# A change to a kernel

A Trainium2 kernel in raw Bass. Each change is traced through the code before it is run; then its result is given, and at the end why.

## The inputs

From the reference program:

~~~python
D_MODEL = 1024
BATCH = 1
SEQ = 512
DEPTH = 2
HEAD_DIM = 64
ROPE_THETA = 10000.0
EPS = 1e-6
N_MIXERS = 2
DIL_GROUPS = ((128, 1), (512, 4), (2048, 16))
N_DIL_GROUPS = len(DIL_GROUPS)
DIL_HEADS = D_MODEL // HEAD_DIM
DIL_WIDTH = DIL_HEADS * HEAD_DIM
DIL_IN = 3 * N_DIL_GROUPS * DIL_WIDTH + DIL_WIDTH
DIFF_HEADS = D_MODEL // HEAD_DIM // 2
DIFF_QK_DIM = HEAD_DIM
DIFF_V_DIM = 2 * HEAD_DIM
DIFF_WIDTH = DIFF_HEADS * DIFF_V_DIM
DIFF_QK_WIDTH = 2 * DIFF_HEADS * DIFF_QK_DIM
DIFF_IN = 2 * DIFF_QK_WIDTH + 2 * DIFF_WIDTH
Q_BLOCK = 128
N_DIL_LAYERS = (DEPTH + 1) // 2
N_DIFF_LAYERS = DEPTH // 2
DEPTH_2 = 1
CHUNK = 64
A_HEADS = 8
A_HEAD_DIM = 64
A_WIDTH = A_HEADS * A_HEAD_DIM
IDX_HEADS = 4
IDX_DIM = 64
TOPK_MAX = 256
REL_BUCKETS = 32
REL_MAX_DIST = 128
SSM_GROUPS = 16
SSM_GROUP_CH = 16
SSM_WIDTH = SSM_GROUPS * SSM_GROUP_CH
SSM_STATE = 64
DT_MIN = 0.001
DT_MAX = 0.1
MEM_TOKENS = 256
MEM_HEADS = 4
MEM_HEAD_DIM = 64
N_BRANCHES = 3
FFN_DIM = 2816
def setup_inputs(seed=0):
    out = dict(first_inputs(seed))
    for name, value in second_inputs(seed + 1).items():
        if name != "x":
            out[name + "_2"] = value
    return out
def setup_inputs(seed=0):
    import zlib
    import numpy as np
    out = dict(_drawn_inputs(seed))
    spreads = {}
    factors = {'diff_lambda_q2': 5.868,
     'diff_lambda_k2': 8.0,
     'ffn1_norm_2': 8.0,
     'mix_norm_2': 8.0,
     'a_q_gain_2': 8.0,
     'a_k_gain_2': 8.0,
     'rel_bias_2': 3.227,
     'ssm_lambda_re_2': 64.0,
     'ssm_lambda_im_2': 44.008,
     'ssm_log_dt_2': 48.264,
     'ssm_b_re_2': 62.32,
     'ssm_b_im_2': 62.656,
     'ssm_c_re_2': 63.424,
     'ssm_c_im_2': 62.68,
     'mem_norm_2': 8.0,
     'm_q_gain_2': 8.0,
     'm_k_gain_2': 8.0,
     'ffn2_norm_2': 22.655,
     'final_norm_2': 7.751,
     'diff_lambda_q1': 6.932,
     'diff_lambda_k1': 8.0}
    for name, (base, spread) in spreads.items():
        noise = np.random.default_rng([zlib.crc32(name.encode()), seed]).standard_normal(out[name].shape)
        drawn = base * np.exp(spread * noise) if base else spread * noise
        out[name] = __import__('jax').numpy.asarray(drawn.astype(out[name].dtype))
    for name, factor in factors.items():
        out[name] = (out[name] * factor).astype(out[name].dtype)
    return out
~~~

## The kernel

This version passes the check below. Parts that the changes do not touch are left out, as marked.

~~~python
import math
from collections import Counter, namedtuple
from contextlib import ExitStack
import numpy as np
import concourse.bass as bass
from concourse import mybir
P = 128
D = 1024
S = 512
NT = S // P
KC = D // P
KP = 2
# ... lines 13 to 15 left out
HD = 64
# ... lines 17 to 28 left out
TOPK = min(256, S // 4)
# ... lines 30 to 34 left out
AX = mybir.AxisListType
# ... lines 36 to 60 left out
NCH = S // CH
# ... lines 62 to 73 left out
class Plan:
# ... lines 75 to 77 left out
        self.bank = [0] * 8
        self.use_of = {}
# ... lines 80 to 82 left out
        self.parts = ((), (), (), ())
# ... lines 84 to 87 left out
    def job(self, kind, *at, banks=()):
        n = self.count[kind]
        self.count[kind] += 1
        use = tuple(self.fill(b) for b in banks)
        self.use_of[kind, n] = use
        self.jobs.append(Job(kind, at, n, use))
        return use
# ... lines 95 to 107 left out
    def panel(self, kind, w, c0, cols, form, at=(), K=KC, src="x", k_first=0, halves=1, after=(), base=0, late=((),) * 4,
              wide=(), look=(2, 2, 2), look_at=(0, 0, 0), order=None, needs=None):
        parted = src in ("x", "hidden")
        pi, n = len(self.panels), self.count["panel", kind]
        self.count["panel", kind] += 1
        use = tuple(self.fill(base + b) for b in range(4))
        if needs is not None:
            pass
        elif src != "x":
            needs = (after,) * 4
        elif form == "feature":
            needs = (tuple(v for part in self.parts for v in part),) * 4
        else:
            needs = self.parts
        self.panels.append(Panel(kind, at, n, w, cols, K, form, src, use, needs, base, late))
        for first in range(0, K, 2 * KP):
            s, last = len(self.steps), first + 2 * KP >= K
            pieces = [self.piece(w, k_first + k, min(KP, K - k), c0, cols, parted, halves, wide[k // KP] if wide else None)
                      for k in (first, first + KP) if k < K]
            if last:
                end = (f"filled{base + 3}", use[3])
            else:
                self.n_step += 1
                end = ("stepped", self.n_step)
            m = first // (2 * KP)
            self.steps.append(Step(pi, pieces, first, last, end, len(self.pieces) + look[m], look_at[m]))
            for b in range(4 if order is None else 0):
                self.job("mac", s, b)
                yield MAC_TIME if parted else RAW_TIME
        for m, b, *half in order or ():
            self.job("mac", len(self.steps) + -K // (2 * KP) + m, b, *half)
            yield MAC_TIME if parted else RAW_TIME
    def tile_parts(self, kind, n, b=None):
        b = 4 + 2 * (n % 2) if b is None else b
        use = self.job(kind, n, b, banks=(b, b + 1))
        self.parts = self.parts[:n] + (((f"drained{b + 1}", use[1]),),) + self.parts[n + 1:]
def interleave(main, side, ratio=1.0, finish=True):
# ... lines 145 to 153 left out
def chain(*streams):
    for stream in streams:
        yield from stream
def both(a, b):
    live = [a, b]
    while live:
        room = 0.0
        for stream in list(live):
            try:
                room += next(stream)
            except StopIteration:
                live.remove(stream)
        yield room
def spread(main, side):
    room = 0.0
    for wanted in side:
        room += wanted
        while room > 0.0:
            room -= next(main, room)
    for _ in main:
        pass
def run_all(stream):
    for _ in stream:
        pass
def norm_input(plan):
    needs = [(), (), (), ()]
    main = plan.panel("v", "dil_w_in", 6 * D, 512, "tile", at=(0,), look_at=(3, 0), needs=needs)
    def tile(n):
        plan.tile_parts("norm_tile", n)
    def lower(n):
        plan.job("lower", n, 4 + 2 * (n % 2))
        needs[n] = plan.parts[n]
# ... lines 186 to 210 left out
BY_TILE = [(m, b) for b in range(4) for m in range(2)]
BY_HALF = [(m, b) for pair in ((0, 1), (2, 3)) for m in range(2) for b in pair]
TURN_BANKS = (4, 4, 6, 4)
def finish_layer(plan, w, next_name, following, form):
    main = plan.panel("y", w, 512, 512, "tile", at=(1,), base=4, wide=(0, 1, 2, 4), look=(6, 4), order=BY_TILE)
# ... lines 216 to 239 left out
    needs = [plan.parts[0], plan.parts[1], (), ()] if form == "tile" else [plan.parts[0] + plan.parts[1], (), (), ()]
# ... lines 241 to 249 left out
    if form == "tile":
        needs[2:] = plan.parts[2:]
    else:
        needs[1] = plan.parts[2] + plan.parts[3]
    if next_name:
        plan.job("gain", next_name)
    return behind
def norm_under(plan, main, lead, spare, next_name, following, form):
    def products(stream, n):
        for _ in range(n):
            next(stream)
    def ready(n):
        return f"drained{n}", plan.panels[at].use[n]
    products(main, lead + spare)
    at = len(plan.panels) - 1
    plan.job("norm_square", 0, ready(0))
    for n in range(1, NT):
        products(main, 1)
        if n > 1:
            plan.tile_parts("norm_tile", n - 2)
        plan.job("norm_scale", n - 1)
        products(main, spare - 1)
        if n > 1:
            plan.job("lower", n - 2, 4 + 2 * (n % 2))
        plan.job("norm_square", n, ready(n))
    needs = [plan.parts[0], plan.parts[1], (), ()] if form == "tile" else [plan.parts[0] + plan.parts[1], (), (), ()]
    behind = following(plan, needs)
    products(behind, 1)
    plan.tile_parts("norm_tile", 2)
    plan.job("norm_scale", 3)
    plan.job("lower", 2, 4)
    products(behind, 1 if form == "tile" else 4)
    plan.tile_parts("norm_tile", 3)
    plan.job("lower", 3, 6)
    if form == "tile":
# ... lines 285 to 291 stand in the diff
        yield from plan.panel("gate", w, c0 + c * 512, 512, "tile", at=(layer, c))
def dilated_layer(plan, begun):
    w = "dil_w_in"
    def projections(u):
        g, hf = u // 2, u % 2
        c = g * D + hf * 512
        if u == 0:
            yield from begun
        elif g < 2:
            yield from plan.panel("v", w, 6 * D + c, 512, "group" if g else "tile", at=(u,))
        yield from plan.panel("rope", w, c, 512, "feature", at=("q", u))
        yield from plan.panel("rope", w, 3 * D + c, 512, "feature", at=("k", u))
# ... lines 304 to 307 left out
        for m, _ in enumerate(plan.panel("vt", w, 6 * D + c, 512, "feature", at=(u,))):
            if m >= 4:
                turns.append(m - 4)
            while len(turns) > 1:
                plan.job("v_turn", u, turns.pop(0), banks=(6,))
            yield
        plan.job("v_turn", u, turns.pop(0), banks=(6,))
    def attention(u):
        g = u // 2
        for slot in range(4 * 4 + 5):
            p, r = divmod(slot, 4)
            if r == 0:
                if p >= 2:
                    plan.job("d_values", u, 2 * p - 3, banks=(7,))
                if 1 <= p <= 4:
                    plan.job("d_turn", u, 2 * p - 2, banks=(6,))
                if p < 4:
                    plan.job("d_score", u, p, 0, banks=(4, 5))
                    if g:
                        plan.job("d_exp", u, 2 * p)
            elif r == 1:
                if p and g == 0:
                    plan.job("d_rest", u, 2 * p - 2, banks=(6,))
                if p < 4 and g == 0:
                    plan.job("d_score", u, p, 1, banks=(4, 5))
# ... lines 333 to 359 left out
    needs = [(), (), (), ()]
    main = plan.panel("y", "dil_w_out", 0, 512, "tile", at=(0,), look=(2, 6), look_at=(2, 0), needs=needs)
# ... lines 362 to 381 left out
def differential_layer(plan):
# ... lines 383 to 427 left out
    def turn_head(h):
        return ((f"drained{4 + h % 4}", plan.job("o_turn", h, banks=(4 + h % 4,))[0]),)
# ... lines 430 to 434 left out
    plan.parts = (sum(ready, ()),) * NT
    late = [(), (), (), ()]
    main = plan.panel("y", "diff_w_out", 0, 512, "tile", at=(0,), late=late, look=(2, 6))
# ... lines 438 to 444 left out
    plan.parts = ((), (), (), ())
# ... lines 446 to 452 left out
def feed_forward(plan, w_in, w_out, side=iter(()), begun=None):
    for lot, chunks in enumerate((range(0, FH), range(FH, FC))):
# ... lines 455 to 465 left out
        for c in range(2 - lot):
            run_all(plan.panel("down", w_out, c * 512, 512, "tile", at=(c,), K=len(chunks), src="hidden", k_first=chunks[0],
                               needs=first_made, late=all_made, look=(2, 3, 4) if lot else (2, 2, 2)))
    return last_down(plan, w_out, all_made)
def before_hybrid(plan):
# ... lines 471 to 491 left out
    for n in range(2):
# ... lines 493 to 495 left out
        plan.job("mem_keys", n, banks=(6,))
        yield
    plan.job("bias_table", banks=(4, 5))
    yield
    plan.job("coefficients")
    for i in range(COEF_PARTS):
# ... lines 502 to 504 left out
        if i % 2 and i >= 3:
            plan.job("bias_head", (i - 3) // 2, banks=(6,))
# ... lines 507 to 513 left out
    for f in range(2):
        plan.job("k_make", f, banks=(4, 5))
# ... lines 516 to 520 left out
    for f in range(4):
        plan.job("p_turn", f, banks=(4 + f % 2,))
        yield
def first_kept(plan, needs):
    return plan.panel("keep", "w_in", 964, 512, "tile", at=("u",), needs=needs, look=(2, 2), look_at=(0, 2), order=BY_HALF)
def hybrid(plan, begun):
# ... lines 527 to 533 stand in the diff
            plan.job("qi_turn", j, banks=(6 + j,))
            yield 1.0
    def turn_q():
        for j in range(4):
            plan.job("q_turn", j, banks=(5 + j % 2,))
            yield 0.5
    def memory_heads():
        for n in range(NT + 2):
            if n < NT:
                plan.job("m_score", n, banks=(5, 6))
            yield 2.0
            if 1 <= n <= NT:
                plan.job("m_turn", n - 1, banks=(7, 4))
            yield 2.0
            if n >= 2:
                plan.job("m_values", n - 2, banks=(7,))
# ... lines 550 to 564 stand in the diff
        plan.job("choose_first")
        plan.job("s_mask", *jobs[0])
        yield FIRST_ROOM
        for n in range(N + 2):
            wait = 0.8 + 0.3 * jobs[min(n, N - 1)][0]
            if n < N:
                plan.job("s_score", *jobs[n], banks=(5, 6))
            if n + 1 < N:
                plan.job("s_mask", *jobs[n + 1])
            yield wait
            if 1 <= n <= N:
                plan.job("s_turn", *jobs[n - 1], banks=(7, 6))
            yield wait
            if n >= 2:
                b, j = jobs[n - 2]
                plan.job("s_values", b, j, banks=(4,) if j == 0 else ())
                if j == 3:
                    yield 0.5
                    plan.job("s_back", b, banks=(5,))
            yield wait
    def state_begin():
# ... lines 586 to 588 left out
        for r in range(2):
            plan.job("ss_turn", r, banks=(4,))
            yield 1.0
        for j in range(2):
            plan.job("qm_turn", j, banks=(6 + j,))
            yield 0.5
    def state_space():
        for comp in range(2):
            plan.job("ss_in", comp, banks=(4,))
            yield 1.0
        for k in range(6):
            plan.job("ss_scan", k)
# ... lines 601 to 607 stand in the diff
            plan.job("q_scale", f)
        for half in range(2):
            plan.job("ss_back", half, banks=(4,))
            yield 1.0
            plan.job("gelu_a", half)
            yield 2.0
            plan.job("gelu_b", half)
            yield 1.0
    def merges():
        after = (("drained5", plan.use_of["m_back", NT - 1][0]),)
        for c in range(2):
            yield from plan.panel("merge", "w_o_m", c * 512, 512, "feature", at=(2, c), K=2, src="qm", after=after)
        for c in range(2):
            plan.job("fetch", 2 + c)
            yield from plan.panel("fold", "w_glu", D + c * 512, 512, "feature", at=(c,), K=2, src="y", after=(("gelu_made", 2),))
            yield from plan.panel("glu", "w_glu", c * 512, 512, "feature", at=(c,), K=2, src="y")
    def gates():
        for n, c in enumerate((4, 5, 2, 3, 0, 1)):
            if n == 5:
                plan.job("fetch", 0)
                plan.job("fetch", 1)
            yield from plan.panel("tanh", w, 1476 + c * 512, 512, "feature", at=(c,))
    run_all(begun)
    plan.job("qm_norm")
# ... lines 632 to 644 stand in the diff
    plan.job("begin")
    dilated_layer(plan, norm_input(plan))
    run_all(finish_layer(plan, "dil_w_out", None, first_values, "tile"))
# ... lines 648 to 654 stand in the diff
    for _ in range(4):
        next(main)
    at = len(plan.panels) - 1
    for n in range(NT):
        for _ in range(2):
            next(main)
# ... lines 661 to 671 left out
def program(nc, I, out):
    ctx = ExitStack()
    with ctx:
# ... lines 675 to 691 left out
        gain_row = sb("gain_row", [P, D])
# ... lines 693 to 697 left out
        bank = [ctx.enter_context(nc.psum_tensor(f"bank{i}", [P, 512], F32)) for i in range(8)]
# ... lines 699 to 703 left out
        plan = make_plan()
        jobs, panels, steps, pieces, use_of = plan.jobs, plan.panels, plan.steps, plan.pieces, plan.use_of
        filled = [sem(f"filled{b}") for b in range(8)]
# ... lines 707 to 713 left out
        v_step, a_step = sem("v_step"), sem("a_step")
# ... lines 715 to 735 left out
        def tile(a, i):
            return a[:, i * P:(i + 1) * P]
        ident = const("ident")
# ... lines 739 to 741 left out
        at = [0]
# ... lines 743 to 748 left out
        at = [4 * S]
        mix = carve(at, 2, D)
        at = [2 * 2 * 4 * S]
# ... lines 752 to 755 left out
        at = [0]
# ... lines 757 to 759 left out
        at = [after_rope]
        E, f_pt, O, rowv = carve(at, 2, 2, S), carve(at, 2, S), carve(at, NT, D), carve(at, 4 * HD)
        o_sq, subln, o_rms = arena[:, ARENA - KEPT:ARENA - KEPT + 512], small[:, 211:212], small[:, 16:48]
        d_scores = [d_scores[:, 0, :], d_scores[:, 1, :], gain_row[:, 0:896]]
        E = [E[:, 0], E[:, 1], gain_row.rearrange("p (a b) -> p a b", a=2)]
        f_stat, neg_lam, lam2, inv_den = small[:, 256:268], small[:, 208:209], small[:, 209:211], small[:, 216:224]
        at = [2 * FH * S]
# ... lines 767 to 776 left out
        at = [after_ff + 2304]
# ... lines 778 to 787 left out
            return coef[:, 8 * i:8 * i + 8]
        powers = [(c8(10 + 3 * k), c8(11 + 3 * k), c8(12 + 3 * k)) for k in range(9)]
        hank, bias = [W_state.rearrange("p c g n -> p (c g n)")[:, 1024 * i:1024 * i + 1024].rearrange("p (a b) -> p a b", a=2) for i in range(2)]
        at = [0]
        merged = carve(at, KC, S)
# ... lines 793 to 799 stand in the diff
        assert at[0] <= after_ff
        at = [0]
        qiT, proj_q, kiT = carve(at, 2, S), carve(at, NT, 512), carve(at, S)
        assert at[0] <= KC * S
        proj_qm = gate_temp.rearrange("p a (b c) -> p (a b) c", b=2)
        yT = U.rearrange("p (h a) b -> p h (a b)", h=2)
        at = [after_ff]
        sel, _ = carve(at, 1280), carve(at, 0)
        z2 = carve(at, 2, S)
        at = [after_ff + 2304]
        h_pt = carve(at, 2, 2, S)
        uc_flat, X = carve(at, 2048), carve(at, 2, 8, NCH)
        assert at[0] <= ARENA - KEPT
        u_rows = X.rearrange("p a b c -> p (a b c)").rearrange("p (n c) -> p n c", n=NT)
# ... lines 814 to 818 left out
        bias_sel = consts[:, v_lo:v_lo + 2048].rearrange("p (a h n) -> p a h n", a=2, h=2)
# ... lines 820 to 822 left out
        m_max, m_den, s_max, s_den = small[:, 16:24], small[:, 24:40], small[:, 56:60], small[:, 40:56]
# ... lines 824 to 851 left out
        selected, limits_set = sem("selected"), sem("limits_set")
        hank_landed = [sem(f"hank_landed{i}") for i in range(2)]
        bias_masked, s_maxed, s_exped = sem("bias_masked"), sem("s_maxed"), sem("s_exped")
        u_stored, u_landed, u_ordered = sem("u_stored"), sem("u_landed"), sem("u_ordered")
# ... lines 856 to 861 left out
        folded_made, merged_made, merged_rounded, merged_parts = (
            sem("folded_made"), sem("merged_made"), sem("merged_rounded"), sem("merged_parts"))
# ... lines 864 to 867 left out
        def place(s, b, half=0):
# ... lines 869 to 897 left out
        def tensor_program(T):
# ... lines 899 to 996 left out
            def f_score(job, u, hh, i):
                buf, nk = u % 2, (i + 1) * P
# ... lines 999 to 1093 left out
            def m_turn(job, i):
                T.wait_ge(drained[6], use_of["m_score", i][1])
                for kb, tb in enumerate((7, 4)):
                    empty(tb, job.use[kb])
                    for n in range(4):
                        ins = T.transpose(tile(bank[tb], n), m_work[:, i % 2, n, kb * P:(kb + 1) * P], ident)
                    ins.then_inc(filled[tb], 1)
            def m_values(job, i):
# ... lines 1102 to 1104 left out
                for n in range(4):
                    h = 2 * (n % 2) + n // 2
                    for kb in range(2):
                        ins = T.matmul(bank[7][:, h * HD:(h + 1) * HD], tile(h_pt[:, i % 2, kb, :], n), mv[:, kb, h * HD:(h + 1) * HD],
                                       start=(kb == 0), stop=(kb == 1))
                ins.then_inc(filled[7], 1)
            def m_back(job, i):
                T.wait_ge(drained[7], use_of["m_values", i][0])
                empty(5, job.use[0])
                for j in range(2):
                    ins = T.transpose(tile(bank[5], j), tile(o_mem[:, i % 2, :], j), ident)
                ins.then_inc(filled[5], 1)
            def i_score(job, b, j):
                nk = (b + 1) * P
# ... lines 1119 to 1124 left out
                for c in range(2):
                    rows = slice(64 * c, 64 * c + 64)
                    T.matmul(bank[5 + c][:, 0:nk], tile(qiT[rows, j, :], b), kiT[rows, 0:nk], start=True, stop=True).then_inc(filled[5 + c], 1)
            def s_score(job, b, j):
                nk = (b + 1) * P
# ... lines 1130 to 1134 left out
                for c in range(2):
                    rows = slice(64 * c, 64 * c + 64)
                    T.matmul(bank[5 + c][:, 0:nk], tile(qaT[rows, j, :], b), kaT[rows, 0:nk], start=True, stop=True).then_inc(filled[5 + c], 1)
            def s_turn(job, b, j):
                T.wait_ge(s_exped, job.n + 1)
                for c in range(2):
# ... lines 1141 to 1147 stand in the diff
                    T.wait_ge(drained[7 - c], use_of["s_turn", job.n][c])
                if j == 0:
                    empty(4, job.use[0])
                for c in range(2):
                    h = 2 * j + c
                    for k in range(b + 1):
                        ins = T.matmul(bank[4][:, h * HD:(h + 1) * HD], tile(h_pt[:, job.n % 2, c, :], k), VK[:, k, :], start=(k == 0), stop=(k == b))
                if j == 3:
                    ins.then_inc(filled[4], 1)
            def s_back(job, b):
                T.wait_ge(drained[4], use_of["s_values", 4 * b][0])
                empty(5, job.use[0])
                for j in range(4):
# ... lines 1161 to 1168 stand in the diff
                    ins = T.transpose(bank[4][:, i * NCH:(i + 1) * NCH], u_by_group[:, g * P:(g + 1) * P], const("ident", NCH)[:, 0:NCH])
                ins.then_inc(filled[4], 1)
            def ss_in(job, comp):
                if comp == 0:
                    T.wait_ge(drained[4], use_of["ss_turn", 1][0])
# ... lines 1174 to 1178 left out
            def ss_out(job, f):
# ... lines 1180 to 1185 left out
                for i in range(4):
# ... lines 1187 to 1190 left out
                    for comp in range(2):
                        for h, b in enumerate((4, 7)):
                            ins = T.matmul(o_[h], X[rows[h], comp, pair, :], V_out[rows[h], comp, pair, GC:], start=False, stop=comp == 1)
                            if i == 3 and comp == 1:
                                ins.then_inc(filled[b], 1)
            def ss_back(job, half):
# ... lines 1197 to 1200 left out
                for s in range(CH):
                    ins = T.transpose(bank[4][:, s * NCH:(s + 1) * NCH], UC[:, s, half * P:(half + 1) * P], const("ident", NCH)[:, 0:NCH])
# ... lines 1203 to 1298 left out
        def vector_program(V):
# ... lines 1300 to 1317 left out
            def consume(p, o):
# ... lines 1319 to 1358 left out
                elif p.kind == "merge":
# ... lines 1360 to 1365 left out
                    if branch == 2:
                        V.scalar_tensor_tensor(merged[:, chunk, :], g, 1.0, psum, ALU.add, ALU.mult).then_inc(drained[o], 1)
                    else:
                        V.scalar_tensor_tensor(g, g, 1.0, psum, ALU.add, ALU.mult).then_inc(drained[o], 1)
                        V.wait_ge(drained[o], p.use[o])
                        V.tensor_tensor(merged[:, chunk, :], merged[:, chunk, :], g, ALU.add).then_inc(parts_added, 1)
                        V.wait_ge(merged_rounded, chunk + 1)
                        V.tensor_tensor(xl[:, chunk, :], merged[:, chunk, :], xh[:, chunk, :].bitcast(F32), ALU.subtract).then_inc(merged_parts, 1)
# ... lines 1374 to 1380 left out
                elif p.kind == "glu":
# ... lines 1382 to 1386 left out
                    V.tensor_tensor(merged[:, chunk, :], merged[:, chunk, :], g, ALU.add).then_inc(merged_made, 1)
# ... lines 1388 to 1409 left out
            def d_score(job, u, p, half):
# ... lines 1411 to 1413 left out
                for c in range(2):
# ... lines 1415 to 1417 left out
                    if g == 0:
# ... lines 1419 to 1421 left out
                        if half:
                            V.wait_ge(drained[b], job.use[c])
                            V.tensor_reduce(st[:, 0:1, hh, ROW - 1], sc[:, 0:P], AX.X, ALU.max, negate=True)
                            V.tensor_reduce(st[:, 1:4, hh, ROW - 1], sc[:, P:896].rearrange("p (a b) -> p a b", a=3),
                                            AX.X, ALU.max, negate=True).then_inc(d_scored, 1)
                    else:
                        m = const("mask_causal")[:, 384:512] if g == 1 else const("mask_16")
                        V.scalar_tensor_tensor(sc[:, 0:512].rearrange("p (a b) -> p a b", a=NT), bank[b][:, :].rearrange("p (a b) -> p a b", a=NT),
                                               HD ** -0.5, m.unsqueeze(1).to_broadcast([P, NT, P]), ALU.mult, ALU.add).then_inc(drained[b], 1)
                        V.wait_ge(drained[b], job.use[c])
                        V.tensor_reduce(st[:, :, hh, ROW - 1], sc[:, 0:512].rearrange("p (a b) -> p a b", a=NT), AX.X, ALU.max,
                                        negate=True).then_inc(d_scored, 1)
# ... lines 1434 to 1437 left out
            def mix_ratio(n):
# ... lines 1439 to 1443 left out
                V.tensor_reduce(mins[i], H[:, :, :, ROW - 1].rearrange("p g h -> p h g"), AX.X, ALU.min).then_inc(v_step, own.up())
                V.wait_ge(v_step, own.n)
                V.tensor_tensor(by_g(corr[i]), mins[i].unsqueeze(1).to_broadcast([P, 3, DIL_HEADS]), H[:, :, :, ROW - 1], ALU.subtract).then_inc(corr_made, 1)
            def mix_weight(n):
# ... lines 1448 to 1451 left out
                V.tensor_reduce(mins[i], dens[i].rearrange("p (g h) -> p h g", g=3), AX.X, ALU.add).then_inc(v_step, own.up())
# ... lines 1453 to 1456 left out
            def mix_scale(n):
                H, b = heads_of(n), n % 2
                V.wait_ge(weights_made, n + 1)
                for g, k in ((0, DIL_HEADS), (1, ACT_HEADS)) if n else ((0, DIL_HEADS), (1, DIL_HEADS), (2, DIL_HEADS)):
                    w = corr[b][:, g * 16:g * 16 + k].unsqueeze(2).to_broadcast([P, k, HD])
                    V.tensor_tensor(H[:, g, 0:k, 0:HD], H[:, g, 0:k, 0:HD], w, ALU.mult).then_inc(heads_scaled, 1)
            def mix_sum(n):
# ... lines 1464 to 1470 left out
                V.tensor_tensor(m, H[:, 0, :, 0:HD], H[:, 1, :, 0:HD], ALU.add).then_inc(v_step, own.up())
                V.wait_ge(v_step, own.n)
                V.tensor_tensor(m, m, H[:, 2, :, 0:HD], ALU.add).then_inc(heads_mixed, 1)
# ... lines 1474 to 1477 left out
            def lambda_():
                V.wait_ge(row_landed, 48)
                for m in range(2):
                    a = 2 * m * HD
                    V.tensor_tensor(rowv[:, a:a + HD], rowv[:, a:a + HD], rowv[:, a + HD:a + 2 * HD], ALU.mult).then_inc(v_step, own.up())
# ... lines 1483 to 1491 left out
            def f_score(job, u, hh, i):
                s, nk = job.n % 3, (i + 1) * P
# ... lines 1494 to 1498 left out
                V.tensor_reduce(f_stat[:, 4 * s:4 * s + 2], E[s][:, :, 0:nk], AX.X, ALU.max, negate=True).then_inc(f_scored, 1)
            def f_combine(job, u, hh, i):
                s, nk = job.n % 3, (i + 1) * P
# ... lines 1502 to 1509 left out
                V.scalar_tensor_tensor(E[s][:, 0, 0:nk], E[s][:, 1, 0:nk], den[:, 1:2], E[s][:, 0, 0:nk], ALU.mult, ALU.add).then_inc(f_combined, 1)
# ... lines 1511 to 1530 left out
            def head_means(a, stat, tmp):
                V.tensor_tensor(tmp, a, a, ALU.mult).then_inc(v_step, own.up())
                V.wait_ge(v_step, own.n)
                V.tensor_reduce(stat, tmp, AX.X, ALU.add).then_inc(v_step, own.up())
                V.wait_ge(v_step, own.n)
                V.tensor_scalar(stat, stat, 1.0 / HD, EPS, ALU.mult, ALU.add).then_inc(head_meaned, heads_meaned.up())
                return heads_meaned.n
            def head_scale(a, stat, n, made_):
                V.wait_ge(head_rstd_made, n)
                V.tensor_tensor(a, a, stat.unsqueeze(2).to_broadcast([P, stat.shape[-1], HD]), ALU.mult).then_inc(made_, 1)
# ... lines 1541 to 1649 left out
                V.tensor_tensor(t, const("ident", GC)[:, 0:GC].unsqueeze(1).to_broadcast([GC, 16, GC]),
                                param("ssm_d")[0:GC].unsqueeze(2).to_broadcast([GC, 16, GC]), ALU.mult).then_inc(v_step, own.up())
# ... lines 1652 to 1660 left out
            def i_score(job, b, j):
                nk = (b + 1) * P
                score = choose[:, 0:nk]
                if b > 1 and j == 0:
                    V.wait_ge(selected, b - 1)
                for c in range(2):
                    pb, h = 5 + c, 2 * j + c
                    rel = choose[:, 1024 + c * 512:1024 + c * 512 + nk]
                    V.wait_ge(filled[pb], job.use[c])
                    V.tensor_scalar(rel if h else score, bank[pb][:, 0:nk], 0.0, w_idx[:, 4 * b + h:4 * b + h + 1], ALU.max,
                                    ALU.mult).then_inc(drained[pb], 1)
                    if h:
                        V.wait_ge(drained[pb], job.use[c])
                        if h > 1:
                            V.wait_ge(v_step, i_at[0])
                        V.tensor_tensor(score, score, rel, ALU.add).then_inc(v_step, own.up())
                        i_at[0] = own.n
                if j:
                    V.wait_ge(v_step, i_at[0])
                    V.tensor_tensor(score[:, nk - P:nk], score[:, nk - P:nk], const("mask_limit"), ALU.add).then_inc(v_step, own.up())
                    i_at[0] = own.n
            i_at = [0]
            def i_top(b):
                score, best = choose[:, 0:(b + 1) * P], small[:, 216:224]
                V.wait_ge(v_step, i_at[0])
# ... lines 1686 to 1688 left out
                i_at[0] = own.n
            def m_score(job, i):
                nm = m_max[:, 4 * (i % 2):4 * (i % 2) + 4]
                for c in range(2):
                    V.wait_ge(filled[5 + c], job.use[c])
                    V.tensor_reduce(nm[:, 2 * c:2 * c + 2], bank[5 + c][:, :].rearrange("p (a b) -> p a b", a=2), AX.X, ALU.max,
                                    negate=True).then_inc(v_step, own.up())
                V.wait_ge(v_step, own.n)
                V.tensor_scalar(nm, nm, HD ** -0.5, None, ALU.mult).then_inc(m_maxed, 1)
            def m_values(job, i):
# ... lines 1699 to 1704 left out
                V.tensor_tensor(o_mem[:, i % 2, :].rearrange("p (j c d) -> p j c d", j=2, c=2),
                                bank[7][:, 0:256].rearrange("p (j c d) -> p j c d", j=2, c=2),
                                den.rearrange("p (c j) -> p j c", c=2).unsqueeze(3).to_broadcast([P, 2, 2, HD]), ALU.mult).then_inc(drained[7], 1)
            def s_score(job, b, j):
                m, nk = job.n % 2, (b + 1) * P
# ... lines 1710 to 1726 stand in the diff
                    use = use_of["s_values", 4 * b][0]
                    V.wait_ge(filled[4], use)
                    V.reciprocal(den, den).then_inc(v_step, own.up())
                    V.wait_ge(v_step, own.n)
                    if b:
                        V.wait_ge(filled[5], use_of["s_back", b - 1][0])
                    V.tensor_tensor(o_tok.rearrange("p (h d) -> p h d", h=8), bank[4][:, :].rearrange("p (h d) -> p h d", h=8),
                                    den.unsqueeze(2).to_broadcast([P, 8, HD]), ALU.mult).then_inc(drained[4], 1)
            def ss_scan(k):
                sh = 1 << k
                n = NCH - sh
                past, now = X[:, :, :, 0:n], X[:, :, :, sh:NCH]
# ... lines 1739 to 1756 left out
            def gelu_a(half):
                y, z = yT[:, half, :], X[:, half].rearrange("p a b -> p (a b)")
# ... lines 1759 to 1764 left out
            def gelu_b(half):
                y, z = yT[:, half, :], X[:, half].rearrange("p a b -> p (a b)")
                V.wait_ge(gelu_tanhed, half + 1)
                V.scalar_tensor_tensor(y, z, 1.0, y, ALU.add, ALU.mult).then_inc(gelu_made, 1)
            for job in jobs:
# ... lines 1770 to 1780 left out
                elif kind in ("norm_tile", "out_tile"):
# ... lines 1782 to 1788 left out
                    V.scalar_tensor_tensor(dst, x[:, n, :], norm_rstd[:, 4 + n:5 + n], gain_row[:, :], ALU.mult, ALU.mult).then_inc(normed, 1)
# ... lines 1790 to 1799 left out
                elif kind == "d_values":
                    u, hh = a
                    V.wait_ge(filled[7], job.use[0])
                    V.tensor_copy(stage[:, u % 2, :, hh, 0:HD], bank[7][:, 0:NT * HD].rearrange("p (a b) -> p a b", a=NT)).then_inc(drained[7], 1)
# ... lines 1804 to 1835 left out
                elif kind == "coefficients":
                    parts = coefficients()
                elif kind == "tables":
                    for _ in parts:
                        pass
                    parts = tables()
# ... lines 1842 to 1874 left out
                elif kind == "s_turn":
                    nk = (a[0] + 1) * P
                    V.wait_ge(filled[6], job.use[1])
                    V.tensor_copy(h_pt[:, job.n % 2, 1, 0:nk], bank[6][:, 0:nk]).then_inc(drained[6], 1)
# ... lines 1879 to 1884 left out
                elif kind == "i_select":
# ... lines 1886 to 1888 left out
                    nk = (b + 1) * P
                    V.wait_ge(v_step, i_at[0])
                    V.tensor_scalar(sel[:, sel_at[b]:sel_at[b] + nk], choose[:, 0:nk], 0.9 * TAKEN, NEG, ALU.is_gt, ALU.mult).then_inc(selected, 1)
# ... lines 1892 to 1899 left out
        def scalar_program(A):
# ... lines 1901 to 1916 left out
            def consume(p, o):
# ... lines 1918 to 1950 left out
                elif p.kind == "keep":
# ... lines 1952 to 1957 left out
                    else:
                        if p.at[0] == "k":
                            A.copy(VK[:, o, :], psum[:, HD:2 * HD])
                            A.copy(proj_k[:, o, 0:HD], psum[:, 0:HD])
                            A.copy(proj_k[:, o, HD:], psum[:, 2 * HD:]).then_inc(drained[o], 1)
# ... lines 1963 to 1979 left out
                elif p.kind == "merge" and p.at[0] == 0:
                    chunk = 4 * p.at[1] + o
                    A.wait_ge(parts_added, chunk + 1)
                    A.copy(xh[:, chunk, :], merged[:, chunk, :]).then_inc(merged_rounded, 1)
# ... lines 1984 to 2012 left out
            def f_exp(job, u, hh, i):
                s, nk = job.n % 3, (i + 1) * P
# ... lines 2015 to 2058 left out
            def m_score(job, i):
                nm, dn = m_max[:, 4 * (i % 2):4 * (i % 2) + 4], m_den[:, 4 * i:4 * i + 4]
                A.wait_ge(m_maxed, i + 1)
                for n in range(4):
                    ins = A.activation(m_work[:, i % 2, n, :], bank[5 + n // 2][:, (n % 2) * MEM:(n % 2 + 1) * MEM], ACT.Exp, scale=HD ** -0.5,
                                       bias=nm[:, n:n + 1], accum_out=dn[:, n:n + 1])
                    if n % 2:
                        ins.then_inc(drained[5 + n // 2], 1)
            def s_exp(job, b, j):
                m, nk = job.n % 2, (b + 1) * P
                if j == 0 and b >= 2:
# ... lines 2070 to 2076 stand in the diff
                b, j = n // 4, n % 4
                nk = (b + 1) * P
                if n == 0:
                    for c in range(2):
# ... lines 2081 to 2084 left out
                A.dma_start(bias_sel[:, n % 2, :, 0:nk], scratch_table[2 * j:2 * j + 2, :, S - nk:S].rearrange("h p n -> p h n")).then_inc(bias_landed[n % 2], 16)
            for job in jobs:
# ... lines 2087 to 2097 left out
                elif kind == "mac":
                    if place(*a) == steps[a[0]].look_at:
                        splits(steps[a[0]].ahead)
                    if steps[a[0]].last and a[2:] != (0,):
                        consume(panels[steps[a[0]].panel], a[1])
# ... lines 2103 to 2113 left out
                elif kind == "mix_weight" and a[0]:
                    n = a[0]
                    A.wait_ge(weights_made, n + 1)
                    for g, h in [(1, h) for h in range(ACT_HEADS, DIL_HEADS)] + [(2, h) for h in range(DIL_HEADS)]:
                        o_ = heads[:, n, g, h * ROW:h * ROW + HD]
# ... lines 2119 to 2137 left out
                elif kind == "f_turn":
                    nk = (a[2] + 1) * P
# ... lines 2140 to 2169 left out
                elif kind == "coefficients":
                    parts = coefficients()
# ... lines 2172 to 2209 left out
                elif kind == "s_turn":
                    nk = (a[0] + 1) * P
# ... lines 2212 to 2214 left out
                elif kind == "u_order":
                    A.wait_ge(u_landed, 16)
                    for f in range(4):
                        A.copy(u_by_group.rearrange("p (g s c) -> p g s c", g=16, s=CH)[:, 4 * f:4 * f + 4],
                               UC.rearrange("p s (g c) -> p g s c", c=GC)[:, 4 * f:4 * f + 4]).then_inc(u_ordered, 1)
# ... lines 2220 to 2239 left out
        def gpsimd_program(G):
# ... lines 2241 to 2277 left out
            for job in jobs:
                kind, a = job.kind, job.at
                if kind == "begin":
                    load_row("pre0", gain_row[:, :], gain_landed)
# ... lines 2282 to 2285 left out
                elif kind == "settled":
                    G.wait_ge(consts_landed, 32)
                elif kind == "mac":
                    if place(*a) == steps[a[0]].look_at:
# ... lines 2290 to 2295 stand in the diff
                        G.wait_ge(o_squared, 8)
                    load_row(a[0], row, row_landed)
                elif kind == "norm_scale":
                    rstd(norm_rstd[:, 4 + a[0]:5 + a[0]], meaned, job.n + 1, rstd_made)
# ... lines 2300 to 2336 left out
                elif kind == "u_chunks":
                    G.wait_ge(u_stored, 16 * NT)
                    G.dma_start(UC.rearrange("p s c -> p (s c)"), scratch_u.rearrange("(p s) c -> p (s c)", s=CH)).then_inc(u_landed, 16)
                    G.memset(X[:, :, :, 0:1], 0.0).then_inc(x_cleared, 1)
# ... lines 2341 to 2356 left out
                elif kind == "s_mask":
                    b, j = a
                    nk, m = (b + 1) * P, job.n % 2
# ... lines 2360 to 2362 left out
                    else:
                        G.wait_ge(selected, b)
                    G.tensor_tensor(bias_sel[:, m, :, 0:nk], bias_sel[:, m, :, 0:nk],
                                    sel[:, sel_at[b]:sel_at[b] + nk].unsqueeze(1).to_broadcast([P, 2, nk]), ALU.add).then_inc(bias_masked, 1)
# ... lines 2367 to 2418 left out
    half, exact = BUCKETS // 2, BUCKETS // 4
# ... lines 2420 to 2467 left out
~~~

## The check

Each version is built for the chip and then run in the instruction-level simulator with its race detector on. The run must end, and the outputs must be finite and agree with the reference within bounds. A version can fail by a data race, a semaphore race, a deadlock, NaN or inf, wrong values, a read of memory that it has not written, or a refusal by the build. The simulator fills memory that was never written with NaN and refuses most reads of bytes that still belong to an earlier tile. The race detector takes semaphore waits and drains, with what follows from them, as order. Queue order serves between TensorE's matmuls and transposes, except in the row-tile case below; on another engine it does not order a compute instruction's write after an earlier compute instruction's read, whatever the distance. It also counts as data races, when nothing orders them, two engines on one PSUM bank and 32-partition quadrant, reads included; two matmuls from different row tiles of one tiling mode into one bank and quadrant; and two Pool instructions in which different Q7 cores both read or both write the same 16 partitions, the cores being counted from each operand's start partition. A wait on an engine's compute instruction covers its earlier compute instructions. Most reads of SBUF or PSUM bytes last written under another tensor's name are refused, padding included.

## Change 1, to the kernel above

~~~diff
--- before.py
+++ after.py
@@ -285,7 +285,8 @@
         needs[2:] = plan.parts[2:]
     else:
         needs[1] = plan.parts[2] + plan.parts[3]
-    plan.job("gain", next_name)
+    if next_name:
+        plan.job("gain", next_name)
     return behind
 def gate_panels(plan, w, c0, layer):
     for c in range(2):
@@ -527,7 +528,7 @@
     w = "w_in"
     def turn_k():
         plan.job("k_norm")
-        yield 4.0
+        yield 7.8
         plan.job("k_turn", banks=(5, 6))
         yield 4.0
         for j in range(2):
@@ -550,15 +551,15 @@
                 yield 2.0
                 plan.job("m_back", n - 2, banks=(5,))
             yield 0.5
-    def choose_keys():
-        for b in range(1, NT):
-            for half in range(2):
-                plan.job("i_score", b, half, banks=(5, 6))
-                yield 1.0
-            for r in range(TOPK // 8):
-                plan.job("i_top", b, r)
-                yield 0.2 * b
-            plan.job("i_select", b)
+    def score_keys(b):
+        for half in range(2):
+            plan.job("i_score", b, half, banks=(5, 6))
+            yield 1.0
+    def choose_keys(b):
+        for r in range(TOPK // 8):
+            plan.job("i_top", b, r)
+            yield 0.2 * b
+        plan.job("i_select", b)
     def sparse_heads():
         jobs = [(b, j) for b in range(NT) for j in range(4)]
         N = len(jobs)
@@ -601,7 +602,7 @@
             yield SCAN_ROOM
         for i in range(2):
             plan.job("q_norm", i)
-        yield 2.0
+        yield 4.7
         for f in range(2):
             plan.job("ss_out", f, banks=(4, 7))
             yield 2.7
@@ -632,13 +633,16 @@
     plan.job("u_chunks")
     spread(plan.panel("keep", w, 512, 452, "tile", at=("k",)), state_begin())
     main = chain(plan.panel("keep", w, 0, 512, "tile", at=("q",)), gates(), merges())
-    spread(main, chain(both(chain(turn_k(), choose_keys()), chain(state_space(), turn_q(), memory_heads())), sparse_heads()))
+    first_keys = chain(turn_k(), score_keys(1), choose_keys(1), score_keys(2), choose_keys(2), score_keys(3))
+    spread(main, chain(both(first_keys, chain(state_space(), turn_q(), memory_heads())), both(choose_keys(3), sparse_heads())))
+    plan.job("gain", "ffn2")
     after = (("drained5", plan.use_of["s_back", NT - 1][0]),)
     for c in range(2):
         plan.job("fetch", 4 + c)
         run_all(plan.panel("merge", "w_o_a", c * 512, 512, "feature", at=(0, c), K=4, src="qa", after=after))
-    plan.parts = ((("merged_parts", 8),),) * 4
-    run_all(plan.panel("w_out", "w_out", 0, 512, "tile", at=(0,), look=(2, 6)))
+    merged = [((("merged_parts", 4 * c + 4),),) * 4 for c in range(2)]
+    run_all(plan.panel("w_out", "w_out", 0, 512, "tile", at=(0,), look=(2, 6), needs=merged[0], late=merged[1]))
+    plan.parts = merged[1]
     return plan.panel("w_out", "w_out", 512, 512, "tile", at=(1,), wide=(0, 1, 2, 3), look=(6, 4), order=BY_TILE)
 def make_plan():
     plan = Plan()
@@ -648,7 +652,7 @@
     differential_layer(plan)
     begun = finish_layer(plan, "diff_w_out", "mix", first_hidden("ffn1_w_in"), "feature")
     main = feed_forward(plan, "ffn1_w_in", "ffn1_w_out", before_hybrid(plan), begun)
-    begun = norm_under(plan, main, 4, 2, "ffn2", first_kept, "tile")
+    begun = norm_under(plan, main, 4, 2, None, first_kept, "tile")
     main = hybrid(plan, begun)
     begun = norm_under(plan, main, 0, 2, "final", first_hidden("ffn2_w_in"), "feature")
     main = feed_forward(plan, "ffn2_w_in", "ffn2_w_out", begun=begun)
@@ -793,7 +797,7 @@
         qaT, qmT, U, gate_temp, kaT = carve(at, 4, S), carve(at, 2, S), carve(at, 16, NCH), carve(at, 2, S), carve(at, S)
         VK, o_tok = carve(at, NT, HD), carve(at, 512)
         choose = carve(at, 2048)
-        h_work = choose.rearrange("p (a h n) -> p a h n", a=2, h=2)
+        h_work = [a.rearrange("p (h n) -> p h n", h=2) for a in (choose[:, 1024:2048], gain_row)]
         kdup = choose[:, 0:1024].rearrange("p (a b c) -> p a b c", a=NT, b=2)
         proj_k = carve(at, NT, 388)
         tiles_at = at[0] - NT * 388
@@ -1141,7 +1145,7 @@
                     tb = 7 - c
                     empty(tb, job.use[c])
                     for k in range(b + 1):
-                        ins = T.transpose(tile(bank[tb], k), tile(h_work[:, job.n % 2, c, :], k), ident)
+                        ins = T.transpose(tile(bank[tb], k), tile(h_work[job.n % 2][:, c, :], k), ident)
                     ins.then_inc(filled[tb], 1)
             def s_values(job, b, j):
                 for c in range(2):
@@ -1161,8 +1165,7 @@
                     ins = T.transpose(tile(bank[5], j), tile(o_tok, j), ident)
                 ins.then_inc(filled[5], 1)
             def ss_turn(job, r):
-                if r == 0:
-                    T.wait_ge(u_ordered, 4)
+                T.wait_ge(u_ordered, 2 * r + 2)
                 empty(4, job.use[0])
                 for i in range(8):
                     g = 8 * r + i
@@ -1710,17 +1713,18 @@
                 if job.n >= 2:
                     V.wait_ge(filled[6], use_of["s_turn", job.n - 2][1])
                 else:
-                    V.wait_ge(selected, NT - 1)
+                    V.wait_ge(selected, NT - 2)
+                    V.wait_ge(v_step, i_at[0])
                 V.wait_ge(bias_masked, job.n + 1)
                 for c in range(2):
                     V.wait_ge(filled[5 + c], job.use[c])
-                    V.scalar_tensor_tensor(h_work[:, m, c, 0:nk], bank[5 + c][:, 0:nk], HD ** -0.5, bias_sel[:, m, c, 0:nk], ALU.mult,
+                    V.scalar_tensor_tensor(h_work[m][:, c, 0:nk], bank[5 + c][:, 0:nk], HD ** -0.5, bias_sel[:, m, c, 0:nk], ALU.mult,
                                            ALU.add).then_inc(drained[5 + c], 1)
                 for c in range(2):
                     V.wait_ge(drained[5 + c], job.use[c])
                 if job.n >= 2:
                     V.wait_ge(s_exped, job.n - 1)
-                V.tensor_reduce(s_max[:, 2 * m:2 * m + 2], h_work[:, m, :, 0:nk], AX.X, ALU.max, negate=True).then_inc(s_maxed, 1)
+                V.tensor_reduce(s_max[:, 2 * m:2 * m + 2], h_work[m][:, :, 0:nk], AX.X, ALU.max, negate=True).then_inc(s_maxed, 1)
             def s_values(job, b, j):
                 if j == 3:
                     den = s_den[:, 8 * (b % 2):8 * (b % 2) + 8]
@@ -2070,7 +2074,7 @@
                     A.wait_ge(drained[4], use_of["s_values", 4 * (b - 2)][0])
                 A.wait_ge(s_maxed, job.n + 1)
                 for c in range(2):
-                    W, d = h_work[:, m, c, 0:nk], 8 * (b % 2) + 2 * j + c
+                    W, d = h_work[m][:, c, 0:nk], 8 * (b % 2) + 2 * j + c
                     ins = A.activation(W, W, ACT.Exp, bias=s_max[:, 2 * m + c:2 * m + c + 1], accum_out=s_den[:, d:d + 1])
                 ins.then_inc(s_exped, 1)
             def load_bias(n):
@@ -2290,6 +2294,8 @@
                         splits(steps[a[0]].ahead)
                 elif kind == "gain":
                     G.wait_ge(normed, NT * (job.n + 1))
+                    if a[0] == "ffn2":
+                        G.wait_ge(filled[6], use_of["s_turn", 15][1])
                     load_row(a[0], gain_row[:, :], gain_landed)
                 elif kind == "row":
                     if a[0] == "post1":
~~~

### Trace

1. The diff in order.
 - `norm_under` issues its "gain" job only if `next_name` is set.
 - `turn_k` yields 7.8 instead of 4.0, and `state_space` yields 4.7 instead of 2.0. Both alter only job placement.
 - `choose_keys` splits into `score_keys(b)` and `choose_keys(b)`. The rounds for block 3 now run beside `sparse_heads`.
 - "gain ffn2" moves after that spread; the "mix" norm call passes `None`.
 - `w_out` gets `needs` merged_parts 4 and `late` 8.
 - `h_work` becomes `choose[:, 1024:2048]` and `gain_row`, with five users reindexed.
 - `ss_turn` waits for `u_ordered` 2r+2.
 - `s_score` on Vector waits for `selected` 2 plus `v_step`.
 - The Pool gain job waits on `filled[6]`.

2. Shapes of `h_work`. `choose` is 2048 wide, so its upper half is [P, 1024], seen as [P, 2, 512]. `gain_row` is `[P, D]` with D=1024, also [P, 2, 512]. `nk` is at most 512. `E` already takes a rearranged `gain_row`, so the form is legal. All users (Vector, Scalar, TensorE) touch SBUF, and every operand starts at partition 0. No space is added.

3. Can a sparse job overwrite a live score? Block 3 keeps its score in `choose[:, 0:512]`, and `i_top` and `i_select` use that range and `small[:, 216:224]`. Even jobs write `choose[:, 1024:2048]`, odd jobs `gain_row`. The upper half was `rel` in `i_score`; the last `i_score` (block 3) ends `first_keys`, so it is planned before any sparse job. Its reads of `rel` are on Vector, and queue order alone would not order the later write. The added `V.wait_ge(v_step, i_at[0])` does: the value is at least that of block 3's last add, and a wait on an engine's compute instruction covers its earlier compute instructions. This closes for job 0.

4. Job 1 writes `gain_row`. Its readers since the "mix" load are the four `norm_tile` instructions for "mix", on Vector and long before; the same `v_step` wait covers them. The earlier DMA into it was the "mix" gain, whose result those tiles read. The "ffn2" load no longer happens at the norm, so no DMA is in flight there.

5. Jobs 2 to 15. Job n waits for `filled[6]` of `s_turn` n-2. In `s_turn`, c=0 uses bank 7 and c=1 uses bank 6, so the bank 6 increment follows both transposes. They wait `s_exped`, which follows `s_maxed`, so Scalar's in-place exp and Vector's reduce on that buffer precede the rewrite. Closed for both parities.

6. Is the moved gain load safe? Job 15 is the last odd job, N=16, and the spread is exhausted before `plan.job("gain", "ffn2")`. Pool waits for `filled[6]` at that use, which trails every access to `gain_row`. The order of gain jobs is unchanged, so `job.n` and `normed >= NT*(n+1)` still match, as does the landed count. The next `norm_tile` comes in the "final" `norm_under`, planned after the load. Pool blocks only on jobs earlier in the plan, so no cycle arises.

7. Does the selection of block 3 come in time? `s_mask` for b=3 makes Pool wait for `selected` 3. TOPK is 128, so there are 16 `i_top` yields, and `i_select(3)` is planned in round 17 of `both`. `sparse_heads` spends round 1 on `FIRST_ROOM` and three rounds per n: n=0 in rounds 2 to 4, n=5 starts in round 17. Mask job 12, the first for b=3, is planned at n=11. Vector therefore meets `i_select(3)` well before any score that needs its mask.

8. Other `selected` waits: `i_score` for b=2 needs 1 and for b=3 needs 2; both selects precede it in `first_keys`. Vector's 2 in jobs 0 and 1 is already met by then. The block 3 select writes `sel` at its own offset while Pool reads blocks 0 to 2; the widths 128+256+384+512 equal the 1280 columns, and the printed slice uses `sel_at[b]`. The body of "choose_first" is left out.

9. Could the larger yields start `merges()` too early, where it reads `use_of["m_back", NT - 1]`? The main stream has 8+48 products before it. Room before the last `m_back` grows by 2.7 from the state side and up to 3.8 from `turn_k`; `score_keys` and `choose_keys` for blocks 1 and 2 are as before. MAC_TIME and SCAN_ROOM are left out. Excluding six SCAN_ROOMs, the room is about 86 against 56 products; a product of four 512-column K chunks, taken several times for split operands, costs a few microseconds by the Trainium skill's TensorE rates. The margin looks ample. More main progress makes the q panel safer for `q_norm`.

10. `merged` aliases `qiT`, `proj_q` and `kiT`. The last reader of `kiT`, `i_score(3)`, now comes no later than before relative to the memory heads, so the first merge still follows it.

11. `w_out`. Step 0 covers chunks 0 to 3, step 1 chunks 4 to 7. `merged_parts` rises once per chunk, in order 4c+o, after `merged_rounded`, so 4 means `xh` and `xl` of chunks 0 to 3 exist. The tuple nesting, four entries of tuples of pairs, equals the old `plan.parts`. `late` is already used for an "x" panel in `diff_w_out`; its wait lines are left out. The second panel takes `plan.parts = merged[1]`, value 8, in time.

12. `ss_turn`. Scalar increments `u_ordered` after each four groups. r=0 reads groups 0 to 7, needing f=0 and 1: value 2. r=1 reads 8 to 15: value 4. `ss_in` waits for the drain of `ss_turn` 1, so nothing downstream starts on partial data. Scalar's drain of r=0 goes to `U`, carved apart from `UC`.

13. No fault follows from the printed lines. The riskiest access is the reuse of `gain_row` as `h_work[1]`; the `v_step` wait at its start and the `filled[6]` wait at "gain ffn2" close its two ends. The remaining doubt is job placement around unseen constants. The forecast is a pass.

Verdict before the run: it passes the check (chance of passing: 86 in 100).

### Result

The version passed the check. It also gave the right result on a Trainium2 chip.

## Why change 1 passed

A near version deadlocked:

~~~text
DeadlockException: Deadlock detected!
simulate(): machine quiescent with 9 timeline(s) still parked — deadlock:
  Core 0: DVE waits for an instruction of its own.
  Core 0: DVE is stuck at I-15194 (EventSemaphore, just before kernel.py:1720): selected (Sem207) is 2 and must be >= 3. DVE I-15305 (TensorScalarPtr, kernel.py:1894) would add 1, but comes 57 instructions after this wait, on the same engine.
  Core 0: PE is stuck at I-9629 (EventSemaphore, just before kernel.py:1141): drained5 (Sem113) is 104 and must be >= 105. ACT I-18246 (TensorCopy, kernel.py:2026) would add 1, but comes 42 instructions after I-18175, where ACT is stuck; 21 more instructions would add to it.
[cut]
~~~

From that version to this one:

~~~diff
--- before.py
+++ after.py
@@ -1714,5 +1714,6 @@
                     V.wait_ge(filled[6], use_of["s_turn", job.n - 2][1])
                 else:
-                    V.wait_ge(selected, NT - 1)
+                    V.wait_ge(selected, NT - 2)
+                    V.wait_ge(v_step, i_at[0])
                 V.wait_ge(bias_masked, job.n + 1)
                 for c in range(2):
~~~

The easiest place to break was Vector's entry into the sparse heads. The change plans `both(choose_keys(3), sparse_heads())`. `s_score` job 0 falls in round 2 of that pairing, but `i_select(3)`, which brings `selected` to 3, falls in round 17, after 16 `i_top` rounds.

The near version kept `V.wait_ge(selected, NT - 1)`, a wait for 3. Vector stopped with `selected` at 2. The increment, I-15305, comes 57 instructions after the wait on the same engine. The Trainium skill's TensorE page calls the Vector queue strict FIFO, so that instruction could not pass the wait. TensorE's stop at `drained5` and ACT's are likely consequences. In the kernel before the change the same wait was safe, because the whole of `choose_keys()` preceded `sparse_heads()`.

`NT - 2` asks for 2, which `i_select(2)` has already supplied. Job 12, the first needing block 3's mask, has its `s_mask` planned at n=11, when `i_select(3)` is already in Vector's queue; Pool's `G.wait_ge(selected, b)` still guards it.

The weaker wait no longer covers block 3's `i_score`, which read `rel` in `choose[:, 1024:2048]`, now `h_work[0]`. `V.wait_ge(v_step, i_at[0])` covers those reads, as does the same wait in `i_top(3, 0)`, which round 1 puts ahead of job 0 on Vector. By the check's rule, queue order would not. A version without that line: not run.

The trace in hindsight. Steps 7 and 8 decided it: `i_select(3)` in round 17, and only 2 asked of `selected`. Step 3 supplied the companion wait on `v_step`.

Step 1 is false at "five users reindexed": besides the definition, four uses change, namely the transpose, `scalar_tensor_tensor`, `tensor_reduce` and the Exp activation.

Step 7 is inexact at "three rounds per n": the extra `yield 0.5` at `j == 3` gives n=5, 9, 13 and 17 a fourth round. n=5 still starts in round 17, so its conclusion stands.

The recount agrees elsewhere: 56 products, room about 86 without the scans, 1280 columns of `sel`.

Step 9's margin rested on the left-out MAC_TIME and a guess at product time. Step 8 left `choose_first` open, step 11 the `late` waits, and step 12 assumed an engine and destination for a drain that is not printed. The pass settles these doubts for the simulator, and the separate chip run gave the right result.

To carry over. When work that increments a semaphore is moved to run beside its waiters on the same in-order engine, recount what each wait can already have received at its new place in the queue. If the wait is lowered, check which earlier reads it also covered and what orders them now.
